# A change to a kernel

A Trainium2 kernel in Tile. Each change is traced through the code before it is run; then its result is given, and at the end why.

## The inputs

From the reference program:

~~~python
D_MODEL = 1024
BATCH = 1
SEQ = 256
DEPTH = 2
N_EVEN = (DEPTH + 1) // 2
N_ODD = DEPTH // 2
N_Q_HEADS = 8
N_KV_HEADS = 2
HEAD_DIM = 64
Q_GROUP = N_Q_HEADS // N_KV_HEADS
WINDOW = 128
ATTN_BLOCK = 128
ALIBI_MAX = 8.0
CONV_WIDTH_B = D_MODEL // 2
CONV_GROUPS_B = 8
CONV_K_B = 3
Q_DIM = N_Q_HEADS * HEAD_DIM
KV_DIM = N_KV_HEADS * HEAD_DIM
EVEN_IN = Q_DIM + 2 * KV_DIM + 3 * CONV_WIDTH_B
EVEN_MIX = Q_DIM + CONV_WIDTH_B
EVEN_SPLITS = (Q_DIM, Q_DIM + KV_DIM, Q_DIM + 2 * KV_DIM, Q_DIM + 2 * KV_DIM + CONV_WIDTH_B, Q_DIM + 2 * KV_DIM + 2 * CONV_WIDTH_B)
LRU_WIDTH = D_MODEL
LRU_HEADS = 8
LRU_HEAD_DIM = LRU_WIDTH // LRU_HEADS
CONV_K_C = 4
LRU_C = 8.0
D_FF = (D_MODEL * 7) // 2
N_EXPERTS = 8
TOP_K = 2
MOE_BLOCK = 128
NORM_EPS = 1e-6
NEG_INF = -1e30
MIX_WIDTH = D_MODEL
FOX_HEADS = MIX_WIDTH // (4 * HEAD_DIM)
MOBA_HEADS = MIX_WIDTH // (4 * HEAD_DIM)
RWKV_HEADS = MIX_WIDTH // (2 * HEAD_DIM)
FOX_WIDTH = FOX_HEADS * HEAD_DIM
RWKV_DECAY_LORA = 64
def setup_inputs(seed=0):
    out = dict(first_inputs(seed))
    for name, value in second_inputs(seed + 1).items():
        if name != "x":
            out[name + "_2"] = value
    return out
def setup_inputs(seed=0):
    import zlib
    import numpy as np
    out = dict(_drawn_inputs(seed))
    spreads = {}
    factors = {'hy_q_gain': 6.197,
     'hy_k_gain': 3.004,
     'rg_gate_a_b': 6.388,
     'rg_gate_x_b': 8.0,
     'ffn1_norm_2': 4.118,
     'mix_norm_2': 2.913,
     'fox_q_gain_2': 8.0,
     'fox_k_gain_2': 8.0,
     'moba_q_gain_2': 8.0,
     'moba_k_gain_2': 8.0,
     'rwkv_k_k_2': 7.026,
     'rwkv_ln_w_2': 6.002,
     'rwkv_ln_b_2': 5.882,
     'xattn_norm_2': 8.0,
     'xattn_mem_norm_2': 8.0,
     'xattn_q_gain_2': 8.0,
     'xattn_k_gain_2': 8.0,
     'ffn2_norm_2': 5.72}
    for name, (base, spread) in spreads.items():
        noise = np.random.default_rng([zlib.crc32(name.encode()), seed]).standard_normal(out[name].shape)
        drawn = base * np.exp(spread * noise) if base else spread * noise
        out[name] = __import__('jax').numpy.asarray(drawn.astype(out[name].dtype))
    for name, factor in factors.items():
        out[name] = (out[name] * factor).astype(out[name].dtype)
    return out
~~~

## The kernel

This version passes the check below. Parts that the changes do not touch are left out, as marked.

~~~python
import math
from contextlib import ExitStack, contextmanager, nullcontext
import concourse.bass as bass
import concourse.tile as tile
from concourse import mybir
FT = mybir.dt.float32
FR = mybir.dt.float32r
I32 = mybir.dt.int32
AF = mybir.ActivationFunctionType
OP = mybir.AluOpType
AX = mybir.AxisListType
P = 128
S = 256
D = 1024
KT = D // P
SLOTS = {"":19,"f":11,"g":14}
FILL = ((2,2,3,1),(4,0,3,1),(4,0,3,1),(4,0,3,1),(4,0,3,1))
FILL0 = 0
RING = 6
AHEAD = 5
SPLIT = 1
WHI = 6
PFILL = (10,6,4,0)
SFILL = 1
XFILL = 3
LG = (4, 4, 4, 4)
LF = (0, 0, 1, 11)
EPS = 1e-6
NEG = -1e30
class Norm:
    def __init__(self, K, x, gcol, raw=False):
        self.K, self.gcol, self.raw = K, gcol, raw
        self.xv = x if callable(x) else lambda b, lo, hi: x[:, b, lo:hi]
        self.hT = []
        self.ss = K.work.tile([P, 2, 2], FT, name="ss", tag="ss", bufs=2)
    def half(self, half):
        K, nc, xv = self.K, self.K.nc, self.xv
        if half == 0 and not self.raw:
            hh, hl = (K.v2(K.ring.tile([P, 2048], FR, name=n, tag="ring")) for n in ("hTh", "hTl"))
            self.hT = [(hh[:, k, :], hl[:, k, :]) for k in range(KT)]
        for kk in range(2):
# ... lines 42 to 49 left out
            for j in range(2):
# ... lines 51 to 55 left out
                nc.scalar.activation(t[0], o, AF.Identity, scale=g)
                nc.vector.scalar_tensor_tensor(t[1], o, g, t[0].bitcast(FT), op0=OP.mult, op1=OP.subtract)
        sq = K.w4("sq")
        for b in range(2):
            nc.scalar.activation(sq, xv(b, half * 512, (half + 1) * 512), AF.Square, accum_out=self.ss[:, half, b:b + 1])
    def stats(self):
        K, nc = self.K, self.K.nc
        v = K.work.tile([P, 2], FT, name="nv", tag="nv", bufs=2)
        nc.vector.tensor_tensor(v, self.ss[:, 0], self.ss[:, 1], op=OP.add)
        nc.vector.tensor_scalar(v, v, 1.0 / D, EPS, op0=OP.mult, op1=OP.add)
        self.v = v
        self.r = K.work.tile([P, 2], FT, name="rstd", tag="rstd", bufs=4)
        K.rsqrt(self.r, v, 2)
    def rows(self):
        K, nc = self.K, self.K.nc
        pr = K.ps("pr", tag="acc")
        for b in range(2):
            nc.tensor.transpose(pr[:, b * P:(b + 1) * P], self.r[:, b:b + 1].to_broadcast([P, P]), K.ident)
        self.rbc = K.work.tile([P, S], FT, name="rbc", tag="rbc", bufs=2)
        nc.vector.tensor_copy(self.rbc, pr[:, :S])
    def start(self, loads):
        K = self.K
# ... lines 78 to 82 left out
        for half in range(2):
            for i, t in enumerate(loads):
                for j in range(t[0][0].shape[-1] // P):
                    for k in range(4 * half, 4 * half + 4):
                        K.mm3(p[i][:, j * S:(j + 1) * S], [u[:, j * P:(j + 1) * P] for u in t[k]], self.hT[k],
                              False, k == KT - 1 and (j + 1) * P == t[0][0].shape[-1])
                if half == 0 and i == 0:
                    self.half(1)
                    self.stats()
        self.rows()
        return p
class Kern:
    def __init__(self, ctx, tc, a):
        self.tc, self.nc, self.a = tc, tc.nc, a
        self.lane = ""
        self.kv, self.aside = {}, {}
        self.table, self.others = None, []
        pool = lambda n, b, **kw: ctx.enter_context(tc.tile_pool(name=n, bufs=b, **kw))
        self.consts = pool("consts", 1)
        self.ring = pool("ring", RING)
        self.whi = pool("whi", WHI)
        self.work = pool("work", 2)
        self.psum = pool("psum", 4, space=bass.MemoryType.PSUM)
    def ps(self, name, dtype=FT, tag="ps", shape=(P, 512)):
        tag = self.lane or tag
        return self.psum.tile(list(shape), dtype, name=name, tag=tag, bufs=2)
    @contextmanager
    def on(self, lane):
        self.lane, old = lane, self.lane
        yield
        self.lane = old
    def fill(self, lane, n=None):
        with self.on(lane):
            while self.aside.get(lane) and n != 0:
                if next(self.aside[lane], self) is self:
                    self.aside[lane] = None
                n = None if n is None else n - 1
    def act(self, out, in_, func, **kw):
        i = self.nc.scalar.activation(out, in_, func, **kw)
        if func in (AF.Exp, AF.Ln):
            if self.table:
                self.behind(i, self.table)
        else:
            self.others.append(i)
    def behind(self, i, before):
        self.tc.add_manual_dep(i.ins, before.ins.name, mybir.DependencyInfo(
            mybir.DependencyClass.NoSync, mybir.DependencyReason.DATA), reason="tables")
    def logs(self):
        self.table = self.nc.scalar.preload_act_table_set("natural_log_exp_and_others")
        for i in self.others:
            self.behind(self.table, i)
        self.others = []
    def wload(self, w, k0, nk, c0, nc_, pieces=1, between=None):
        return self.wsplit(self.wfetch(w, k0, nk, c0, nc_, pieces, between), nk, nc_)
    def wfetch(self, w, k0, nk, c0, nc_, pieces=1, between=None):
        nc = self.nc
        src = w[k0 * P:(k0 + nk) * P, c0:c0 + nc_].rearrange("(k p) c -> p k c", p=P)
        t = self.ring.tile([P, 2048], FT, name="wt", tag="ring")
        tv, q = t[:, :nk * nc_].rearrange("p (k c) -> p k c", c=nc_), nk // pieces
        for i in range(pieces):
            nc.sync.dma_start(tv[:, i * q:(i + 1) * q], src[:, i * q:(i + 1) * q])
            if between and i == 0:
                between()
        return t
    def wsplit(self, t, nk, nc_):
        nc = self.nc
        out = []
        step = max(1, 1024 // nc_)
        for k in range(0, nk, step):
            n = min(step, nk - k)
            h = self.whi.tile([P, 1024], FR, name="wh", tag="whi")
            lo = self.whi.tile([P, 1024], FR, name="wl", tag="wlo")
            m, s = slice(0, n * nc_), slice(k * nc_, (k + n) * nc_)
            nc.scalar.activation(h[:, m], t[:, s], AF.Copy)
            nc.vector.tensor_tensor(lo[:, m], t[:, s], h.bitcast(FT)[:, m], op=OP.subtract)
            out += [[u[:, i * nc_:(i + 1) * nc_] for u in (h, lo)] for i in range(n)]
        return out
    def mm3(self, out, l, r, first, last):
        nc = self.nc
        nc.tensor.matmul(out, l[0], r[0], start=first, stop=False)
        nc.tensor.matmul(out, l[0], r[1], start=False, stop=False)
        nc.tensor.matmul(out, l[1], r[0], start=False, stop=last)
    def setup(self):
        nc, c = self.nc, self.consts
        jp = c.tile([P, P], FT, name="jp")
        nc.gpsimd.iota(jp, pattern=[[1, P]], base=0, channel_multiplier=-1, allow_small_or_imprecise_dtypes=True)
        self.jp = jp
        self.ident = c.tile([P, P], FT, name="ident")
        nc.vector.tensor_scalar(self.ident, jp, 0.0, None, op0=OP.is_equal)
        self.ones = c.tile([P, P], FT, name="ones")
        nc.vector.memset(self.ones, 1.0)
        self.bones = c.tile([P, P], FT, name="bones")
# ... lines 175 to 177 left out
        self.zero = c.tile([1, P], FR, name="zero")
        nc.vector.tensor_scalar(self.zero, jp[0:1, 0:1].to_broadcast([1, P]), 0.0, None, op0=OP.mult)
        self.magic = c.tile([P, 16], I32, name="magic")
        nc.vector.memset(self.magic, 0x5F1FFFF9)
    def pack(self, name, specs, dma):
        nc = self.nc
        st = self.w4("rows", P)
        if any(ap.shape[1] % P and ap.shape[1] != 64 for _, ap in specs):
            nc.gpsimd.memset(st, 0.0)
        col = self.consts.tile([P, sum(len(keys) * -(-ap.shape[1] // P) for keys, ap in specs)], FT, name=name)
        r = 0
        out = {}
        for keys, ap in specs:
# ... lines 191 to 195 left out
            elif n % P == 0:
                dma.dma_start(st[r:r + m * k, :], ap.rearrange("m (k c) -> (m k) c", c=P))
            else:
                for i in range(m):
                    s = r + i * k
# ... lines 201 to 209 left out
    def first_columns(self):
        self.colN = self.pack("colN", [(["norm_mix0", "norm_mix1"], self.a["norm_mix"])], self.nc.sync)
    def block1_columns(self):
        a = self.a
        self.colA = self.pack("colA", [
            (["norm_ffn0", "norm_ffn1"], a["norm_ffn"]),
            ([f"hy_conv{k}" for k in range(3)], a["hy_conv_w"][0]),
            (["hy_q_gain"], a["hy_q_gain"]), (["hy_k_gain"], a["hy_k_gain"])], self.nc.sync)
    def block2_columns(self):
# ... lines 219 to 226 left out
        for key in ("w0", "a0", "k_k", "k_a", "r_k", "ln_w", "ln_b"):
            v = a[f"rwkv_{key}_2"]
            spec.append((two(key), v.rearrange("l h d -> l (h d)") if key == "r_k" else v))
        self.colC = self.pack("colC", spec, self.nc.gpsimd)
    def rsqrt(self, out, v, n, rep=1):
        nc = self.nc
        t = self.work.tile([P, 2, 8], FT, name="nwt", tag="nwt", bufs=4)
        g = self.work.tile([P, 8], I32, name="nwg", tag="nwg", bufs=4)
        nc.vector.tensor_scalar(g[:, :n], v.bitcast(I32), 1, None, op0=OP.arith_shift_right)
        nc.vector.tensor_tensor(g[:, :n], self.magic[:, :n], g[:, :n], op=OP.subtract)
        y = g[:, :n].bitcast(FT)
        for i, (a, b) in enumerate(((1.68191391, -0.703952253), (1.5, -0.5))):
            nc.vector.tensor_tensor(t[:, 0, :n], y, y, op=OP.mult)
            nc.vector.scalar_tensor_tensor(t[:, 0, :n], t[:, 0, :n], b, v, op0=OP.mult, op1=OP.mult)
            o, u = out if i else t[:, 1, :n], t[:, 0, :n]
            if i and rep > 1:
                u, y = (z[:, :, None].to_broadcast([P, n, rep]) for z in (u, y))
            nc.vector.scalar_tensor_tensor(o, u, a, y, op0=OP.add, op1=OP.mult)
            y = o
    def advance(self):
        self.cur = self.subs.pop(0) if self.subs else None
        return next(self.cur) if self.cur else None
    def go(self, x, subs, out):
        self.subs, self.out = subs, out
        n = self.advance()
        n.half(0)
        while self.cur:
            cur = self.cur
            for _ in cur:
                pass
            assert cur is not self.cur
    def store(self, x, h):
        o = self.out.rearrange("(b p) d -> p b d", p=P)
        self.nc.sync.dma_start(o[:, :, h * 512:(h + 1) * 512], x[:, :, h * 512:(h + 1) * 512])
    def out_acc(self):
        t = [self.ps("acc", tag=g) for g in ("f", "f", "g", "g")]
        return [[t[2 * h + b] for h in range(2)] for b in range(2)]
    def out_chunk(self, acc, lhs, w, first):
        for _ in self.out_chunky(acc, lhs, w, first):
            pass
    def out_chunky(self, acc, lhs, w, first):
        for i in range(len(lhs)):
            for b in range(2):
                for h in range(2):
                    self.mm3(acc[b][h], [t[:, b * P:(b + 1) * P] for t in lhs[i]],
                             [u[:, h * 512:(h + 1) * 512] for u in w[i]], first and i == 0, False)
                    yield
    def finish(self, x, acc, lhs, w, scale, first=False):
        nc = self.nc
        n = len(lhs)
        nxt = self.advance()
        def mm(h, b):
            for i in range(n):
                self.mm3(acc[b][h], [t[:, b * P:(b + 1) * P] for t in lhs[i]],
                         [u[:, h * 512:(h + 1) * 512] for u in w[i]], first and i == 0, i == n - 1)
        def add(h, b):
            xv = x[:, b, h * 512:(h + 1) * 512]
            nc.vector.scalar_tensor_tensor(xv, acc[b][h], scale if isinstance(scale, float) else scale[:, b:b + 1], xv,
                                           op0=OP.mult, op1=OP.add)
        for b in range(2):
# ... lines 287 to 289 left out
        if nxt:
            nxt.half(0)
        else:
            self.store(x, 0)
        mm(1, 1)
        for b in range(2):
            add(1, b)
        if not nxt:
            self.store(x, 1)
    def w4(self, name, n=512, dt=FT, bufs=None):
        assert n <= 512
        return self.work.tile([P, n], dt, name=name, tag="s" + self.lane, bufs=SLOTS[self.lane])
    def proj2(self, w, c0, hT, name, load=None, tag="ps"):
        t = load or self.wload(w, 0, KT, c0, 256)
        p = self.ps(name, tag=tag)
        for j in range(2):
            for k in range(KT):
                self.mm3(p[:, j * S:(j + 1) * S], [u[:, j * P:(j + 1) * P] for u in t[k]], hT[k], k == 0, k == KT - 1)
        return p
    def proj2y(self, w, c0, hT, name):
        t = self.wload(w, 0, KT, c0, 256)
        p = self.ps(name)
        for j in range(2):
            for k in range(KT):
                self.mm3(p[:, j * S:(j + 1) * S], [u[:, j * P:(j + 1) * P] for u in t[k]], hT[k], k == 0, k == KT - 1)
                if k % 2:
                    yield
        return p
    def bc2(self, r):
        return r[:, None, :].to_broadcast([P, 2, S])
    @staticmethod
    def v2(t):
        return t.rearrange("p (j s) -> p j s", s=S)
    def split2(self, src, hh, hl):
        self.nc.scalar.activation(hh, src, AF.Copy)
        self.nc.vector.tensor_tensor(hl, src, hh.bitcast(FT), op=OP.subtract)
    def headnorm(self, q, n, width):
        sq = self.w4("hn_sq")
        self.nc.scalar.activation(sq[:, :n * S], q, AF.Square)
        return self.head_rsqrt(sq, n, width, 1.0 / width, EPS)
    def token_rsqrt(self, sq, width, nv):
# ... lines 331 to 333 left out
        for i in range(2 * n):
            nc.tensor.matmul(p[:, i * h:(i + 1) * h], sq[i // 4][:, i % 4 * P:(i % 4 + 1) * P],
                             self.bones[:, 0:P:64] if h == 2 else self.ones[:, 0:1], start=True, stop=True)
        e = self.work.tile([P, 2], FT, name="hn_e", tag="hn_e", bufs=2)
        nc.vector.tensor_scalar(e, nv, EPS, None, op0=OP.mult)
        t = self.work.tile([P, 2 * n * h], FT, name="tn_t", tag="tn_t", bufs=2)
# ... lines 340 to 344 left out
    def head_rsqrt(self, v, n, width, scale, eps, op=OP.add):
# ... lines 346 to 348 left out
        for i in range(2 * n):
            nc.tensor.matmul(p[:, i * h:(i + 1) * h], v[:, i * P:(i + 1) * P],
                             self.bones[:, 0:P:64] if h == 2 else self.ones[:, 0:1], start=True, stop=True)
        t = self.work.tile([P, 8], FT, name="hn_t", tag="hn_t", bufs=4)
        nc.vector.tensor_scalar(t[:, :m], p[:, :m], scale, eps, op0=OP.mult, op1=op)
        if h == 1:
            self.rsqrt(t[:, :m], t[:, :m], m)
        else:
            self.rsqrt(v[:, :n * S].rearrange("p (m c) -> p m c", c=width), t[:, :m], m, width)
        for i in range(2 * n):
            l = t[:, i:i + 1].to_broadcast([P, P]) if h == 1 else v[:, i * P:(i + 1) * P]
            nc.tensor.transpose(p[:, i * P:(i + 1) * P], l, self.ident)
        return p[:, :n * S]
    def ffn(self, x, gcol, wg, g0, wu, u0, wd, F, scale, hooks={}):
        nc = self.nc
        n = Norm(self, x, gcol())
        load = lambda c: [self.wload(wg, 0, KT, g0 + c, 256), self.wload(wu, 0, KT, u0 + c, 256)]
        t = load(0)
        yield n
# ... lines 368 to 370 left out
        if scale != 1.0:
            rs = self.work.tile([P, 2], FT, name="rs", tag="rs", bufs=2)
            nc.vector.tensor_scalar(rs, r, scale, None, op0=OP.mult)
        acc = None
        prev = None
        for c in range(0, F, 256):
            if c:
                t = load(c)
                p = [self.proj2(None, 0, n.hT, "pg", t[i]) for i in range(2)]
            t1 = self.v2(self.w4("ft1"))
            nc.vector.tensor_tensor(t1, self.v2(p[0]), self.bc2(rbc), op=OP.mult)
            self.act(t1, t1, AF.Silu)
            hid = self.mul_split(p[1], t1.rearrange("p j s -> p (j s)"))
            if c // 256 in hooks:
                hooks[c // 256]()
            if prev is not None:
                acc = acc or self.out_acc()
                self.out_chunk(acc, prev, self.wload(wd, (c - 256) // P, 2, 0, D), c == 256)
            prev = [[u[:, j * S:(j + 1) * S] for u in hid] for j in range(2)]
        self.finish(x, acc, prev, self.wload(wd, (F - 256) // P, 2, 0, D), rs)
    def mul_split(self, a, b):
        nc = self.nc
        t = self.w4("ms")
        nc.vector.tensor_tensor(t, a, b, op=OP.mult)
        hh = self.w4("msh", dt=FR)
        hl = self.w4("msl", dt=FR)
        nc.scalar.activation(hh, t, AF.Copy)
        nc.vector.tensor_tensor(hl, t, hh.bitcast(FT), op=OP.subtract)
        return hh, hl
    def outproj(self, x, parts, scale):
        acc = self.out_acc()
        for i, (lhs, w) in enumerate(parts[:-1]):
            self.out_chunk(acc, lhs, w(), i == 0)
        self.finish(x, acc, parts[-1][0], parts[-1][1](), scale, len(parts) == 1)
    def attn4(self, *args, **kw):
        g = self.attn4y(*args, **kw)
        while True:
            try:
                next(g)
            except StopIteration as e:
                return e.value
    def attn4y(self, Q, K, V, bias, sink=None, extra=None, y=None):
        nc = self.nc
        y = y or (self.w4("ayh", dt=FR), self.w4("ayl", dt=FR))
        S_, P_ = [None] * 4, [None] * 4
        def scores(h):
# ... lines 417 to 426 left out
            sm = self.work.tile([P, 4, 2], FT, name="at_m", tag="at_m", bufs=4)
# ... lines 428 to 443 left out
        def transposed(h):
            pp = self.ps("pp", tag="acc")
            for i in range(3):
                nc.tensor.transpose(pp[:, i * P:(i + 1) * P], S_[h][:, i * P:(i + 1) * P], self.ident)
            P_[h] = self.w4("at_pt", 384)
            nc.scalar.activation(P_[h], pp[:, :384], AF.Copy)
        def values(t):
            yp = self.ps("yp", tag="acc")
            for b in range(2):
                for kb in range(b + 1):
                    for hh in range(2):
                        i = b + kb
                        nc.tensor.matmul(yp[hh * 64:hh * 64 + 64, b * P:(b + 1) * P], V(t, hh, kb),
                                         P_[2 * t + hh][:, i * P:(i + 1) * P], start=kb == 0, stop=kb == b)
            self.split2(yp[:, :S], *[u[:, t * S:(t + 1) * S] for u in y])
# ... lines 459 to 463 left out
    def tok_major(self, v, n, name):
        nc = self.nc
        out = self.w4(name, 2 * n * P)
        o = out.rearrange("p (b c) -> p b c", b=2)
        for b in range(2):
            p = self.ps("tm", tag="acc")
            for t in range(n):
                nc.tensor.transpose(p[:, t * P:(t + 1) * P], v[:, t * S + b * P:t * S + (b + 1) * P], self.ident)
            nc.scalar.activation(o[:, b], p[:, :n * P], AF.Copy)
        return o
    def hybrid(self, x, second):
# ... lines 475 to 480 left out
        C = self.colA
# ... lines 482 to 490 left out
        sinks = self.work.tile([P, 8], FT, name="sinks", tag="sinks", bufs=1)
        nc.gpsimd.dma_start(sinks, a["hy_sinks"][0:1].to_broadcast([P, 8]))
        gq = self.work.tile([P, 1], FT, name="gq", tag="gq", bufs=1)
# ... lines 494 to 508 left out
        def query(pr):
            q1 = qn[pr]
            nc.vector.tensor_tensor(self.v2(q1), self.v2(pq[pr]), self.bc2(rbc), op=OP.mult)
            rq = self.headnorm(q1, 2, 64)
            nc.vector.scalar_tensor_tensor(q1, q1, gq, rq, op0=OP.mult, op1=OP.mult)
        def attention(pr):
            def bias(s, sp, t, hh):
                h = 4 * pr + 2 * t + hh
                nc.vector.scalar_tensor_tensor(s, dn, 2.0 ** -(h + 1), sp, op0=OP.mult, op1=OP.add)
            return self.attn4y(lambda t: qn[pr][:, t * S:(t + 1) * S], lambda t: kd[:, pr * S:(pr + 1) * S],
                               lambda t, hh, b: vt[:, b, pr * 64:pr * 64 + 64], bias,
                               sink=lambda t, hh: sinks[:, 4 * pr + 2 * t + hh:4 * pr + 2 * t + hh + 1], y=ys[pr])
# ... lines 521 to 532 left out
        def attend(pr):
            out[pr] = yield from attention(pr)
        self.aside["g"], self.aside["f"] = attend(0), attend(1)
        def step(k=None):
            for lane in "gf":
                self.fill(lane, k)
# ... lines 539 to 564 left out
    def lru_setup(self):
# ... lines 566 to 571 left out
        c = self.consts.tile([P, 2, 8], FT, name="lruc")
        t = self.work.tile([P, 5, 8], FT, name="lrut", tag="lrut", bufs=1)
# ... lines 574 to 588 left out
    def lru(self, x):
# ... lines 590 to 596 left out
        TS = lambda j: slice(j * S, (j + 1) * S)
        Y = []
        def gates():
            for pr in range(4):
                p = yield from self.proj2y(w, pr * 256, hT, "py")
                Y.append(self.w4("lru_y"))
                nc.vector.tensor_tensor(self.v2(Y[pr]), self.v2(p), self.bc2(rbc), op=OP.mult)
        self.aside = {"f": self.memory(0) if "mem_2" in a else None, "g": gates()}
        G = [self.wload(a[f"rg_gate_{k}_w"][0].rearrange("h i j -> (h i) j"), 0, KT, 0, P) for k in "ax"]
        XC, RG, IG = [], [], []
# ... lines 607 to 630 left out
        TH = []
# ... lines 632 to 641 left out
        last = [nc.scalar.activation(th, th, AF.Sqrt, scale=-1.0) for th in TH][-1]
        for lane in "gf":
            self.fill(lane)
        parts = []
        for pr in range(4):
# ... lines 647 to 652 left out
            nc.vector.tensor_tensor_scan(XC[pr], aa, th, 0.0, op0=OP.mult, op1=OP.add)
            self.behind(nc.scalar.activation(Y[pr], Y[pr], AF.Gelu_apprx_tanh), last)
            y = self.mul_split(Y[pr], XC[pr])
            parts.append(([[u[:, TS(j)] for u in y] for j in range(2)], lambda pr=pr: self.wload(wo, 2 * pr, 2, 0, D)))
        self.outproj(x, parts, 1.0)
    NE = 8
    FE = 3584
    def moe_setup(self):
        nc, c = self.nc, self.consts
        self.iota = c.tile([P, P], FT, name="iota")
        nc.gpsimd.iota(self.iota, pattern=[[1, P]], base=0, channel_multiplier=0, allow_small_or_imprecise_dtypes=True)
        self.desc = c.tile([P, 2, 8], FT, name="desc")
        nc.gpsimd.iota(self.desc, pattern=[[0, 2], [-1, 8]], base=8, channel_multiplier=0,
                       allow_small_or_imprecise_dtypes=True)
        self.wr = c.tile([P, KT, self.NE], FT, name="wr")
        nc.gpsimd.dma_start(self.wr, self.a["moe_router"][0].rearrange("(k p) e -> p k e", p=P))
    def route(self, x, n):
# ... lines 670 to 673 left out
        small = lambda n, k=8: self.work.tile([P, 2, k], FT, name="r_" + n, tag="r_" + n, bufs=1)
# ... lines 675 to 694 left out
        e = small("e", 1)
        nc.vector.tensor_tensor(e, m[:, :, 1:2], m[:, :, 0:1], op=OP.subtract)
        nc.scalar.activation(e, e, AF.Exp)
        nc.vector.tensor_scalar(g[:, :, 1:2], e, 1.0, None, op0=OP.add)
        nc.vector.reciprocal(g[:, :, 0:1], g[:, :, 1:2])
        nc.vector.tensor_tensor(g[:, :, 1:2], e, g[:, :, 0:1], op=OP.mult)
        M, G = small("M"), small("G")
# ... lines 702 to 705 left out
        before = self.w4("before", P)
        nc.vector.tensor_scalar(before, self.jp, 0.0, None, op0=OP.is_gt)
# ... lines 708 to 713 left out
        most = self.work.tile([P, 1], FT, name="most", tag="most", bufs=1)
        nc.vector.tensor_tensor(tot[:, 1], tot[:, 0], tot[:, 1], op=OP.add)
        nc.vector.tensor_reduce(most, tot[:, 1], axis=AX.X, op=OP.max)
        nc.vector.tensor_tensor(rk, rk, p[:, 0:16].rearrange("p (b e) -> p b e", b=2), op=OP.add)
        nc.vector.tensor_tensor(rk[:, 1], rk[:, 1], tot[:, 0], op=OP.add)
        mi = self.work.tile([P, 1], I32, name="mosti", tag="mosti", bufs=1)
        nc.vector.tensor_copy(mi, most)
        self.G, self.rank, self.most = G, rk, mi
        xs = []
        for b in range(2):
            xs.append([])
            for h in range(2):
                hi = self.w4("xsh", dt=FR)
                nc.scalar.activation(hi, x[:, b, h * 512:(h + 1) * 512], AF.Identity, scale=r[:, b:b + 1])
                xs[b].append(hi)
        self.xs, self.xr = xs, r
    def lows(self, x):
        xs = []
        for b in range(2):
            xs.append([])
            for h in range(2):
                lo = self.w4("xsl", dt=FR)
                self.nc.vector.scalar_tensor_tensor(lo, x[:, b, h * 512:(h + 1) * 512], self.xr[:, b:b + 1],
                                                    self.xs[b][h].bitcast(FT), op0=OP.mult, op1=OP.subtract)
                xs[b].append((self.xs[b][h], lo))
        return xs
    def pair(self, e0, off, gcol, xs):
        nc = self.nc
        oh = []
        for b in range(2):
            o = self.w4("oneh", 256, dt=FR)
            for i in range(2):
                nc.vector.tensor_scalar(o[:, i * P:(i + 1) * P], self.iota, float(off),
# ... lines 747 to 750 left out
        for kk in range(KT // 2):
            p = self.ps("pxg", tag="f")
            for j in range(2):
                k = 2 * kk + j
                n = 0
                for b in range(2):
                    for part in range(2):
                        nc.tensor.matmul(p[:, j * S:(j + 1) * S], xs[b][k // 4][part][:, (k % 4) * P:(k % 4 + 1) * P],
                                         oh[b], start=n == 0, stop=n == 3)
                        n += 1
            hi, lo = self.w4("xgh", dt=FR), self.w4("xgl", dt=FR)
            for j in range(2):
                k = 2 * kk + j
                sl = slice(j * S, (j + 1) * S)
                nc.scalar.activation(hi[:, sl], p[:, sl], AF.Identity, scale=gcol[:, k:k + 1])
                nc.vector.scalar_tensor_tensor(lo[:, sl], p[:, sl], gcol[:, k:k + 1], hi.bitcast(FT)[:, sl],
                                               op0=OP.mult, op1=OP.subtract)
                xg.append((hi[:, sl], lo[:, sl]))
        p = self.ps("pot", tag="f")
        for i in range(2):
            for b in range(2):
                nc.tensor.transpose(p[:, (i * 2 + b) * P:(i * 2 + b + 1) * P], oh[b].bitcast(FT)[:, i * P:(i + 1) * P],
                                    self.ident)
        t = self.w4("onehT", dt=FR)
        nc.scalar.activation(t, p, AF.Copy)
        oT = [t[:, :256], t[:, 256:]]
        p = self.ps("pgs", tag="f")
# ... lines 778 to 780 left out
                                 self.G[:, b, e0 + i:e0 + i + 1], start=b == 0, stop=b == 1)
        gs = self.work.tile([P, 2], FT, name="gs", tag="gs", bufs=2)
        nc.vector.tensor_copy(gs, p[:, :2])
        return xg, gs, oT
    def expert(self, x, e, xg, gs, oT, end, ahead):
        nc, a = self.nc, self.a
        wg, wu, wd = (a[n][0, e] for n in ("moe_w_gate", "moe_w_up", "moe_w_down"))
        i = e % 2
        lhs = [[u[:, i * P:(i + 1) * P] for u in t] for t in xg]
        ya, prev = None, None
        for c in range(0, self.FE + 512, 512):
            if c < self.FE:
                pg, pu = self.ps("pg"), self.ps("pu")
                for q, w in ((pg, wg), (pu, wu)):
                    for kh in range(2):
                        t = ahead.pop(0) if ahead else self.wfetch(w, 4 * kh, 4, c, 512)
                        t = t if isinstance(t, list) else self.wsplit(t, 4, 512)
                        for k in range(4):
                            self.mm3(q, lhs[4 * kh + k], t[k], kh + k == 0, 4 * kh + k == KT - 1)
                s = self.w4("es")
                self.act(s, pg, AF.Silu)
                nc.vector.tensor_tensor(s, pu, s, op=OP.mult)
                pt = self.ps("pt", tag="acc")
                for j in range(4):
                    nc.tensor.transpose(pt[:, j * P:(j + 1) * P], s[:, j * P:(j + 1) * P], self.ident)
                hid = self.w4("eh", dt=FR), self.w4("el", dt=FR)
                self.split2(pt, *hid)
            if prev is not None:
                if ya is None:
                    ya = [self.ps("ya", tag="g") for _ in range(2)]
                k0 = (c - 512) // P
                for kh in range(2):
                    t = self.wload(wd, k0 + 2 * kh, 2, 0, D)
                    for h in range(2):
                        for k in range(2):
                            kt = k0 + 2 * kh + k
                            self.mm3(ya[h], [u[:, (2 * kh + k) * P:(2 * kh + k + 1) * P] for u in prev],
                                     [u[:, h * 512:(h + 1) * 512] for u in t[k]], kt == 0, kt == self.FE // P - 1)
            prev = hid
        nxt = None
        for h in range(2):
            y = self.w4("yh", dt=FR), self.w4("yl", dt=FR)
            nc.scalar.activation(y[0], ya[h], AF.Identity, scale=gs[:, i:i + 1])
            nc.vector.scalar_tensor_tensor(y[1], ya[h], gs[:, i:i + 1], y[0].bitcast(FT), op0=OP.mult, op1=OP.subtract)
            for b in range(2):
                p = self.ps("psc", tag="f")
# ... lines 827 to 829 left out
                nc.vector.tensor_tensor(xv, p, xv, op=OP.add)
            if end and h == 0:
                nxt = self.advance()
                if nxt:
                    nxt.half(0)
            if end and not nxt:
                self.store(x, h)
    def experts(self, x, off, gcol, end, ahead):
        xs = []
        def inputs():
            if not xs:
                with self.on(""):
                    xs.extend(self.lows(x))
            return xs
        for e0 in range(0, self.NE, 2):
            with self.on("g") if e0 // 2 % 2 else nullcontext():
                t = self.pair(e0, off, gcol, inputs)
            for i in range(2):
                self.expert(x, e0 + i, *t, end and e0 + i == self.NE - 1, ahead)
    def moe(self, x):
        gcol = self.colA["norm_ffn1"]
        n = Norm(self, x, gcol, raw=True)
        yield n
        ahead = [self.wfetch(self.a[("moe_w_gate", "moe_w_up")[i // 2 % 2]][0, 0], i % 2 * 4, 4, i // 4 * 512, 512)
                 for i in range(AHEAD)]
        self.route(x, n)
        ahead[:SPLIT] = [self.wsplit(t, 4, 512) for t in ahead[:SPLIT]]
        most = self.nc.values_load(self.most[0:1, 0:1], min_val=0, max_val=S)
        with self.tc.If(most > P):
            ts = [u[:, :1].bitcast(FT) for t in ahead[:SPLIT] for j in (0, 2) for u in t[j]] + ahead[SPLIT:]
            kept = self.work.tile([1, len(ts)], FT, name="kept", tag="kept", bufs=1)
# ... lines 861 to 864 left out
    def block2_setup(self):
        nc, c = self.nc, self.consts
        px = self.w4("px", P, dt=I32).rearrange("p (i c) -> p i c", c=32)
        nc.gpsimd.iota(px[:, 0], pattern=[[0, 32]], base=0, channel_multiplier=1)
        nc.gpsimd.iota(px[:, 1], pattern=[[1, 32]], base=0, channel_multiplier=0)
        self.diag2 = c.tile([P, 2], I32, name="diag2")
# ... lines 871 to 877 left out
        for m in (1, 2, 4, 8, 16):
            t = c.tile([P, 32], I32, name=f"lvl{m}")
            w = self.work.tile([P, 32], FT, name="lw", tag="lw", bufs=2)
            nc.vector.tensor_tensor(w, pf[:, 0], pf[:, 1], op=OP.is_lt if m == 1 else OP.is_gt)
            nc.vector.scalar_tensor_tensor(w, pf[:, 2], float(m), w, op0=OP.is_ge, op1=OP.mult)
            nc.vector.scalar_tensor_tensor(t, pf[:, 2], float(2 * m), w, op0=OP.is_lt, op1=OP.mult)
            self.lvl.append(t)
        self.eye32 = c.tile([P, 32], FT, name="eye32")
        nc.vector.tensor_scalar(self.eye32, pf[:, 2], 0.0, None, op0=OP.is_equal)
        self.reset = c.tile([P, S], FT, name="reset")
        nc.vector.memset(self.reset, 1.0)
        nc.vector.memset(self.reset[:, 0:S:64], 0.0)
        self.mask3 = c.tile([P, 3, P], FT, name="mask3")
# ... lines 891 to 893 left out
        self.sel = c.tile([P, 4], FT, name="sel")
# ... lines 895 to 898 left out
    def rope_setup(self):
# ... lines 900 to 909 left out
        fcol = self.work.tile([P, 1], FT, name="fcol", tag="fcol", bufs=1)
# ... lines 911 to 924 left out
        self.sin = c.tile([P, S], FT, name="sin")
        self.cos = c.tile([P, S], FT, name="cos")
# ... lines 927 to 930 left out
        self.rotm = c.tile([P, P], FT, name="rotm")
# ... lines 932 to 936 left out
    def memory(self, l):
        nc, a, C = self.nc, self.a, self.colB
        wkv = a["xattn_w_kv_2"][l]
        mt = self.ring.tile([P, 2048], FT, name="mem", tag="ring").rearrange("p (b d) -> p b d", b=2)
# ... lines 941 to 957 left out
        for kh in range(2):
# ... lines 959 to 970 left out
    def xattn(self, x, l):
# ... lines 972 to 982 left out
        gq = self.work.tile([P, 1], FT, name="xgq", tag="xgq", bufs=1)
# ... lines 984 to 990 left out
        def scores(h):
# ... lines 992 to 996 left out
            sm = self.work.tile([P, 3, 2], FT, name="x_m", tag="x_m", bufs=4)
# ... lines 998 to 1007 left out
        def transposed(h):
            pp = self.ps("xpp", tag="g")
            for b in range(2):
                for kb in range(2):
                    nc.tensor.transpose(pp[:, kb * S + b * P:kb * S + (b + 1) * P],
                                        S_[h][:, b * S + kb * P:b * S + (kb + 1) * P], self.ident)
            P_[h] = self.w4("xpt")
            nc.scalar.activation(P_[h], pp, AF.Copy)
        def values(pr):
            yp = self.ps("xyp")
            for j in range(2):
                h = 2 * pr + j
                for kb in range(2):
                    nc.tensor.matmul(yp[:, j * S:(j + 1) * S], vs[kb][:, h * P:(h + 1) * P],
                                     P_[h][:, kb * S:(kb + 1) * S], start=kb == 0, stop=kb == 1)
            y = self.w4("xyh", dt=FR), self.w4("xyl", dt=FR)
            self.split2(yp, *y)
            parts.append(([[u[:, j * S:(j + 1) * S] for u in y] for j in range(2)],
                          lambda: self.wload(wo, 2 * pr, 2, 0, D)))
# ... lines 1027 to 1032 left out
    Z_FOX, Z_MOBA, Z_RWKV = 0, 772, 1540
    def softmax_heads(self, l, hT, rbc, c0, qg, kg, rope, bias=None, extra=None, sums=None):
        nc = self.nc
        w = self.a["mix_w_in_2"][l]
        g8 = self.work.tile([P, 1], FT, name="g8", tag="g8", bufs=2)
# ... lines 1038 to 1062 left out
            def bias(s, sp, t, hh):
                nc.vector.tensor_tensor(s, sp, mk, op=OP.add)
        return self.attn4y(lambda t: q[:, t * S:(t + 1) * S], lambda t: k[:, t * S:(t + 1) * S],
                           lambda t, hh, b: vt[:, b, t * P + hh * 64:t * P + hh * 64 + 64], bias, extra=extra)
    def fox(self, l, hT, rbc):
# ... lines 1068 to 1075 left out
        fb = self.work.tile([4, 1], FT, name="fb", tag="fb", bufs=2)
# ... lines 1077 to 1079 left out
        ct = self.work.tile([P, 2, 4], FT, name="fct", tag="fct", bufs=2)
        nc.vector.tensor_tensor(z, p[:4, :S], rbc[:4], op=OP.mult)
        def sums():
            nc.vector.tensor_scalar(z, z, fb, None, op0=OP.add)
            nc.vector.scalar_tensor_tensor(u, z, -1.0, z, op0=OP.mult, op1=OP.max)
            self.act(u, u, AF.Exp, scale=-1.0)
            self.act(u, u, AF.Ln, bias=1.0)
            nc.vector.scalar_tensor_tensor(z, z, 0.0, u, op0=OP.min, op1=OP.subtract)
            nc.vector.tensor_tensor_scan(c[:4], self.ones[:4, 0:1].to_broadcast([4, S]), z, 0.0, op0=OP.mult, op1=OP.add)
            nc.vector.tensor_copy(c[64:68], c[:4])
            p = self.ps("pct", tag="acc")
            for b in range(2):
                nc.tensor.transpose(p[:, b * 4:b * 4 + 4], c[:4, b * P:(b + 1) * P], self.ident[:4, :4])
            nc.vector.tensor_copy(ct, p[:, :8].rearrange("p (b h) -> p b h", b=2))
        mk = self.mask3.rearrange("p i k -> p (i k)")
        def extra(o, t, hh, b):
            r = slice(hh * 64, hh * 64 + 4)
            nc.tensor.matmul(o, self.sel[r, 2 * t + hh:2 * t + hh + 1].to_broadcast([4, P]), c[r, :(b + 1) * P],
                             start=True, stop=False)
        def bias(s, sp, t, hh):
            h = 2 * t + hh
            for b in range(2):
                o = slice(b * P, b * P + (b + 1) * P)
                nc.vector.scalar_tensor_tensor(s[:, o], sp[:, o], ct[:, b, h:h + 1], mk[:, o], op0=OP.add, op1=OP.add)
        return (yield from self.softmax_heads(l, hT, rbc, self.Z_FOX, C[f"fox_q{l}"], C[f"fox_k{l}"], False, bias, extra,
                                              sums))
    def moba(self, l, hT, rbc):
        C = self.colB
        return (yield from self.softmax_heads(l, hT, rbc, self.Z_MOBA, C[f"moba_q{l}"], C[f"moba_k{l}"], True))
    def rwkv_small(self, l):
        nc, a, C = self.nc, self.a, self.colC
        d = {}
        om = self.work.tile([P, 24], FT, name="om", tag="om", bufs=2)
# ... lines 1113 to 1121 left out
    def rwkv(self, l, hT, rbc, plo, pk0, done):
# ... lines 1123 to 1125 left out
        V = nc.vector
        mu, om = C[f"mu{l}"], d["om"]
        pc = lambda key, i: C[f"{key}{l}"][:, i:i + 1]
        HALF = lambda i: slice(i * 64, i * 64 + 64)
        TS = lambda j: slice(j * S, (j + 1) * S)
        def shifted(p, n, m0, name, rows=P):
            z, f = self.w4(name + "z"), self.w4(name)
            for j in range(n):
                V.tensor_tensor(z[:rows, TS(j)], p[:rows, TS(j)], rbc[:rows], op=OP.mult) if n == 1 else None
            if n == 2:
                V.tensor_tensor(self.v2(z), self.v2(p), self.bc2(rbc), op=OP.mult)
            for j in range(n):
                i = m0 + j
                nc.scalar.activation(f[:rows, TS(j)], z[:rows, TS(j)], AF.Identity, scale=om[:rows, i:i + 1])
                o = f[:rows, j * S + 1:(j + 1) * S]
                V.scalar_tensor_tensor(o, z[:rows, j * S:(j + 1) * S - 1], mu[:rows, i:i + 1], o, op0=OP.mult, op1=OP.add)
            return f
        pk1 = self.proj2(w, z0 + 768, hT, "pk", tag="f")
        lo = shifted(plo, 1, 12, "lo")
        self.act(lo[:64, :S], lo[:64, :S], AF.Tanh)
        self.fill("g", PFILL[0])
        def key(tp, p):
            k = shifted(p, 2, 4 + 2 * tp, "k")
            sq = self.w4("kksq")
            for j in range(2):
                nc.scalar.activation(sq[:, TS(j)], k[:, TS(j)], AF.Square, scale=pc("k_k", 2 * tp + j))
            return k, self.head_rsqrt(sq, 2, 64, 1.0, 1e-24, OP.max)
# ... lines 1153 to 1168 left out
        cmid = self.work.tile([P, 4, 2], FT, name="cmid", tag="cmid", bufs=2)
        cend = self.work.tile([P, 4, 2], FT, name="cend", tag="cend", bufs=2)
# ... lines 1171 to 1193 left out
        BE, KA, KS = [], [], []
        AR = [self.w4("ar").rearrange("p (b i s) -> p b i s", b=2, i=2) for _ in range(4)]
# ... lines 1196 to 1219 left out
        def rest():
# ... lines 1221 to 1236 left out
            g2 = self.ring.tile([P, 2, 512], FT, name="g2", tag="ring")
# ... lines 1238 to 1264 left out
        vt = lambda t, hh, b: VT[t // 2][:, b, (t % 2) * P + hh * 64:(t % 2) * P + hh * 64 + 64]
        def gram(lst, i, name, also=None, tag="acc", lane=""):
            res = []
            for hh in range(2):
# ... lines 1269 to 1287 left out
        GRP = [slice(g * 32, g * 32 + 32) for g in range(4)]
# ... lines 1289 to 1293 left out
        ND = pair("ND")
        def first(hh, tp, p):
            us = slice(4 * tp, 4 * tp + 4)
            for r in GRP:
                nc.scalar.activation(u3(ND[hh])[r, us], p.rearrange("p (n s) -> p n s", n=4)[r, :, r], AF.Copy)
            if tp:
                V.copy_predicated(u3(T2_[hh]), self.lvl[0][:, None, :].to_broadcast([P, 8, 32]), u3(ND[hh]))
                V.transpose(TI[hh], T2_[hh])
        NT = gram(BE, 0, "gN", first)
        nt = lambda t, hh, b: NT[hh][t // 2][:, t % 2, b]
        tb = [(u, u // 2, u % 2) for u in range(8)]
        for m in range(1, 5):
            n = 2 ** m
            cols = lambda x_: x_.rearrange("p (u q s c) -> p u q s c", s=2, c=n, u=x_.shape[-1] // 32)[:, :, :, 0, :]
            X = pair("X")
# ... lines 1309 to 1326 left out
        X = pair("X")
        TT = [self.w4("TT") for _ in range(2)]
# ... lines 1329 to 1371 left out
        GB = [gram_b(0)]
# ... lines 1373 to 1385 left out
        for b in range(2):
            R = self.w4("R")
# ... lines 1388 to 1418 left out
            if b == 0:
# ... lines 1420 to 1425 left out
                fac = self.work.tile([P, 4, 1], FT, name="fac", tag="fac", bufs=2)
# ... lines 1427 to 1476 left out
        def softmaxes():
            done["fox"] = yield from (yield from self.fox(l, hT, rbc))
            done["moba"] = yield from (yield from self.moba(l, hT, rbc))
            with self.on(""):
                done["acc"] = self.out_acc()
            for i, (name, k0) in enumerate((("fox", 0), ("moba", 6))):
                yield from self.out_chunky(done["acc"], done[name], ld(k0)(), i == 0)
# ... lines 1484 to 1486 left out
        for lane in "gf":
# ... lines 1488 to 1490 left out
STAGES = {
# ... lines 1492 to 1505 left out
def NEEDS(stages):
    base = {"norm_mix", "norm_ffn", "hy_conv_w", "hy_q_gain", "hy_k_gain"}
    if any("_" in s for s in stages):
        base |= set(BLOCK2)
    return sorted(base | {n for s in stages for n in STAGES[s.split("_")[0]]})
def build(tc, a, out, stages):
    with ExitStack() as ctx:
        K = Kern(ctx, tc, a)
        nc = tc.nc
        x = K.work.tile([P, 2, D], FT, name="x", tag="x", bufs=1)
        def load(h):
            nc.sync.dma_start(x[:, :, h * 512:(h + 1) * 512],
                              a["x"][0].rearrange("(b p) d -> p b d", p=P)[:, :, h * 512:(h + 1) * 512])
# ... lines 1519 to 1560 left out
ORDER = ["hybrid", "ffn0", "lru", "moe", "f1_0", "mix_0", "xa_0", "f2_0", "f1_1", "mix_1", "xa_1", "f2_1"]
def kernel(**inputs):
# ... lines 1563 to 1567 left out
    for name in NEEDS(ORDER) + ["x"]:
        v = np.ascontiguousarray(inputs[name])
        arrays[f"in_{name}"] = v
        aps[name] = nc.dram_tensor(f"in_{name}", v.shape, mybir.dt.from_np(v.dtype), kind="ExternalInput").ap()
    out = nc.dram_tensor("out", (1, S, D), FT, kind="ExternalOutput").ap()
# ... lines 1573 to 1577 left out
~~~

## The check

Each version is built for the chip and then run in the instruction-level simulator with its race detector on. The run must end, and the outputs must be finite and agree with the reference within bounds. A version can fail by a data race, a semaphore race, a deadlock, NaN or inf, wrong values, a read of memory that it has not written, or a refusal by the build. The simulator fills memory that was never written with NaN and refuses most reads of bytes that still belong to an earlier tile. Tile gives a tile its slot at its first write; tiles of one tag take their slots in the order in which the code first writes them, while other ready work may be reordered; a deadlock over slots is found when the kernel is built.

## Change 1, to the kernel above

~~~diff
--- before.py
+++ after.py
@@ -119,6 +119,7 @@
                 n = None if n is None else n - 1
     def act(self, out, in_, func, **kw):
         i = self.nc.scalar.activation(out, in_, func, **kw)
+        self.last_act = i
         if func in (AF.Exp, AF.Ln):
             if self.table:
                 self.behind(i, self.table)
@@ -126,7 +127,7 @@
             self.others.append(i)
     def behind(self, i, before):
         self.tc.add_manual_dep(i.ins, before.ins.name, mybir.DependencyInfo(
-            mybir.DependencyClass.NoSync, mybir.DependencyReason.DATA), reason="tables")
+            mybir.DependencyClass.NoSync, mybir.DependencyReason.DATA), reason="order")
     def logs(self):
         self.table = self.nc.scalar.preload_act_table_set("natural_log_exp_and_others")
         for i in self.others:
@@ -144,7 +145,7 @@
             if between and i == 0:
                 between()
         return t
-    def wsplit(self, t, nk, nc_):
+    def wsplit(self, t, nk, nc_, after=None):
         nc = self.nc
         out = []
         step = max(1, 1024 // nc_)
@@ -153,8 +154,12 @@
             h = self.whi.tile([P, 1024], FR, name="wh", tag="whi")
             lo = self.whi.tile([P, 1024], FR, name="wl", tag="wlo")
             m, s = slice(0, n * nc_), slice(k * nc_, (k + n) * nc_)
-            nc.scalar.activation(h[:, m], t[:, s], AF.Copy)
-            nc.vector.tensor_tensor(lo[:, m], t[:, s], h.bitcast(FT)[:, m], op=OP.subtract)
+            i = nc.scalar.activation(h[:, m], t[:, s], AF.Copy)
+            j = nc.vector.tensor_tensor(lo[:, m], t[:, s], h.bitcast(FT)[:, m], op=OP.subtract)
+            if after and k == after[0]:
+                for own, first in ((i, after[1]), (j, after[2])):
+                    if first is not None:
+                        self.behind(own, first)
             out += [[u[:, i * nc_:(i + 1) * nc_] for u in (h, lo)] for i in range(n)]
         return out
     def mm3(self, out, l, r, first, last):
@@ -296,9 +301,10 @@
             add(1, b)
         if not nxt:
             self.store(x, 1)
-    def w4(self, name, n=512, dt=FT, bufs=None):
+    def w4(self, name, n=512, dt=FT, lane=None):
         assert n <= 512
-        return self.work.tile([P, n], dt, name=name, tag="s" + self.lane, bufs=SLOTS[self.lane])
+        lane = self.lane if lane is None else lane
+        return self.work.tile([P, n], dt, name=name, tag="s" + lane, bufs=SLOTS[lane])
     def proj2(self, w, c0, hT, name, load=None, tag="ps"):
         t = load or self.wload(w, 0, KT, c0, 256)
         p = self.ps(name, tag=tag)
@@ -723,7 +729,7 @@
         for b in range(2):
             xs.append([])
             for h in range(2):
-                hi = self.w4("xsh", dt=FR)
+                hi = self.w4("xsh", dt=FR, lane="f")
                 nc.scalar.activation(hi, x[:, b, h * 512:(h + 1) * 512], AF.Identity, scale=r[:, b:b + 1])
                 xs[b].append(hi)
         self.xs, self.xr = xs, r
@@ -732,7 +738,7 @@
         for b in range(2):
             xs.append([])
             for h in range(2):
-                lo = self.w4("xsl", dt=FR)
+                lo = self.w4("xsl", dt=FR, lane="f" if b + h < 2 else None)
                 self.nc.vector.scalar_tensor_tensor(lo, x[:, b, h * 512:(h + 1) * 512], self.xr[:, b:b + 1],
                                                     self.xs[b][h].bitcast(FT), op0=OP.mult, op1=OP.subtract)
                 xs[b].append((self.xs[b][h], lo))
@@ -787,19 +793,21 @@
         wg, wu, wd = (a[n][0, e] for n in ("moe_w_gate", "moe_w_up", "moe_w_down"))
         i = e % 2
         lhs = [[u[:, i * P:(i + 1) * P] for u in t] for t in xg]
-        ya, prev = None, None
+        ya, prev, mul = None, None, None
         for c in range(0, self.FE + 512, 512):
             if c < self.FE:
                 pg, pu = self.ps("pg"), self.ps("pu")
                 for q, w in ((pg, wg), (pu, wu)):
                     for kh in range(2):
                         t = ahead.pop(0) if ahead else self.wfetch(w, 4 * kh, 4, c, 512)
-                        t = t if isinstance(t, list) else self.wsplit(t, 4, 512)
+                        late = (2, None, mul) if q is pg and kh == 0 and mul is not None else None
+                        t = t if isinstance(t, list) else self.wsplit(t, 4, 512, late)
                         for k in range(4):
                             self.mm3(q, lhs[4 * kh + k], t[k], kh + k == 0, 4 * kh + k == KT - 1)
                 s = self.w4("es")
                 self.act(s, pg, AF.Silu)
-                nc.vector.tensor_tensor(s, pu, s, op=OP.mult)
+                silu = self.last_act
+                mul = nc.vector.tensor_tensor(s, pu, s, op=OP.mult)
                 pt = self.ps("pt", tag="acc")
                 for j in range(4):
                     nc.tensor.transpose(pt[:, j * P:(j + 1) * P], s[:, j * P:(j + 1) * P], self.ident)
@@ -810,7 +818,7 @@
                     ya = [self.ps("ya", tag="g") for _ in range(2)]
                 k0 = (c - 512) // P
                 for kh in range(2):
-                    t = self.wload(wd, k0 + 2 * kh, 2, 0, D)
+                    t = self.wsplit(self.wfetch(wd, k0 + 2 * kh, 2, 0, D), 2, D, (0, silu, None) if kh and c < self.FE else None)
                     for h in range(2):
                         for k in range(2):
                             kt = k0 + 2 * kh + k
~~~

### Trace

1. The hunks, in order.
   - `act` stores its instruction in `self.last_act`.
   - `behind` changes only a reason string.
   - `wsplit` gains `after`, keeps the ScalarE copy `i` and the VectorE subtract `j`, and may add edges to them (tags `whi` and `wlo`).
   - `w4` drops `bufs` and gains `lane`, which picks the tag `"s"+lane` and its slot count.
   - `route` moves the four `xsh` tiles to tag `sf`.
   - `lows` moves the `xsl` tiles with `b + h < 2` to `sf`.
   - `expert` adds `mul`, `silu` and `late`, and hands edges to two kinds of `wsplit` call.
   - No PSUM tag, shape, index or semaphore is written by hand.

2. Does `w4` still give every caller the same tile? With `lane=None`, the line `lane = self.lane if lane is None else lane` gives the old tag. The empty string is a real lane and is not lost, because the test is `is None`. The old `bufs` argument was unused in the body. No printed caller passes it; the calls on left-out lines cannot be checked.

3. The sizes in `sf`. `xsh` and `xsl` are [128, 512] float32r, 2048 bytes per partition. Lane `f` already takes full-width tiles through `w4` (for example the `sq` that `half` makes for `memory` under `fill`), and `assert n <= 512` bounds them. `SLOTS["f"]` stays 11, so the pool does not grow.

4. The count in `sf` during the mixture stage. `route` writes hi for (0,0), (0,1), (1,0), (1,1): four tiles. `lows` writes lo for (0,0), (0,1), (1,0) in `sf`, since their sums are 0, 1, 1. The one for (1,1) has sum 2 and goes to `None`, which is lane `""` because `inputs` runs under `self.on("")`. So 7 of 11 slots are taken and one of 19 in `s`, where the old code held eight in `s`. Pressure in `s` falls by seven.

5. Is something else alive in `sf` at that moment? `lru` sets `self.aside` with `"f": self.memory(0)` and drains both lanes with `for lane in "gf": self.fill(lane)` before its output projection. Working tiles of that generator are therefore issued before `moe` writes `xsh`. Results of `memory(0)` kept for `xattn` may also be `w4` tiles in `sf`; lines 941 to 970, which decide that, are left out. The reads shown are `vs[kb][:, h * P:(h + 1) * P]` for `kb` 0 and 1, at most one 512-wide tile each. If the keys took two tiles as well, that is four, and 4 + 7 = 11 would fit exactly. More than four would make the seventh `xs` tile wait for `xattn`, which comes after the experts, and that would be a slot deadlock. The printed lines do not show more than four, nor do they prove four.

6. Does any other code of `moe` need an `sf` slot while the seven are held? `pair` runs in lane `""` or `"g"`. Its `tag="f"` calls are `ps` calls in the PSUM pool, a different pool. `expert` uses `w4("es")`, `"eh"`, `"yh"` in lane `""`. `nxt.half(0)` asks `w4("sq")` in the current lane, which is `""` there. No printed `fill` runs inside the experts. So nothing in the printed code asks `sf` for a slot and then blocks a reader of `xs`.

7. A second `experts` call under the `If` is on left-out lines (861 to 864). Each call has its own `xs = []`, so each makes three `sf` lows and one `s` low. A first call's lows are last read by its `pair(6, ...)`, before a second call writes new ones. The count stays 7, because the hi tiles are the same four.

8. Do the matmuls read written bytes? `xs[b].append((self.xs[b][h], lo))` still pairs the same hi with its lo. `activation(hi, ...)` fills all 512 columns and `scalar_tensor_tensor(lo, ...)` reads `self.xs[b][h].bitcast(FT)` after it. Operands are SBUF with the same engines as before, and Tile tracks the accesses whatever the tag.

9. The `late` edge. For the gate weight, `wsplit(t, 4, 512, late)` has step 1024 // 512 = 2, so `k` is 0 then 2, and `after[0]` = 2 meets the second piece. `after[1]` is None and is skipped; `after[2]` is `mul`.
   - At c = 0 `mul` is None, so there is no edge.
   - At c = 512 the second lo subtract goes behind the multiply of c = 0.
   - At c = 3072, the last trip with gates, it goes behind that of c = 2560.
   - At c = 3584 = FE the branch is skipped.
   Both ends are VectorE, in queue order, which the Trainium skill states is strict FIFO for VectorE; a NoSync edge is only an ordering and both read through data edges that Tile tracks itself.

10. Could this edge close a cycle? `mul(c)` needs `pu(c)`, whose splits come earlier in the code, and `es` written by Silu. The held subtract belongs to c + 512. The `wlo` ring has 6 slots and its tiles are first written in code order, so the multiply never needs a later `wlo` tile. The PSUM `ps` tag has two buffers, `pg` and `pu`; releasing `pu(c)` needs `mul(c)`, again earlier code. All edges point backward.

11. The down-projection edge. `wsplit(wfetch(wd, ..., 2, 0, D), 2, D, (0, silu, None))` has step 1, so k = 0 matches and the ScalarE copy goes behind `silu`. The condition is `kh and c < self.FE`. At c = 512, kh = 1, `silu` is the Silu of c = 512, written above it. At c = 0 `prev` is None, so the block is skipped. At c = 3584 the condition gives None. The name is therefore always bound, and `silu` needs only gate matmuls of the same trip. `prev` for this projection comes from the trip before. No backward wait appears.

12. Is `last_act` the Silu? `self.act(s, pg, AF.Silu)` is immediately followed by the read. The `i` inside `wsplit` is rebound only within the comprehension's own scope, after use. The `i = e % 2` of `expert` is a separate local. Replacing `wload` by `wsplit(wfetch(...))` is its definition, with `pieces=1`.

13. Is an edge ever drawn across the `If`? `mul` and `silu` are locals of one `expert` call, and `mul` starts at None each time. The split of `ahead` in `moe` passes no `after`. Both ends of each edge thus lie in one block.

14. Weighing. The edges all run backward in the code on one engine, and the data paths are unchanged. The riskiest new access is the seventh `sf` tile, the lo of (1,0): `SLOTS["f"]` = 11 leaves four slots for anything kept by `memory(0)`, whose lines are unseen. A deadlock at build would be the first failure if that is too few. The printed lines point to a fit, so the forecast is that the version passes.

Verdict before the run: it passes the check (chance of passing: 82 in 100).

### Result

The version passed the check. It also gave the right result on a Trainium2 chip.

## Why change 1 passed

A near version deadlocked:

~~~text
DeadlockException: Deadlock detected!
Tile es_5385 (needed by I-5386, InstActivation from kernel.py::121) is waiting for a slot of tag 's' of pool 'work' (bufs=19); all of that tag's slots are held by eh_5291, el_5292, onehT_5184, xgh_5128, xgh_5143, xgh_5158, xgh_5173, xgl_5129, xgl_5144, xgl_5159, xgl_5174, xsh_5065, xsh_5067, xsh_5069, xsh_5071, xsl_5111, xsl_5113, xsl_5115, xsl_5117.
Tile wt_5467 (needed by I-5468, InstDMACopy from kernel.py::144) is waiting for a slot of tag 'ring' of pool 'ring' (bufs=6); all of that tag's slots are held by wt_4958, wt_4960, wt_4962, wt_4964, wt_5421, wt_5445.
[cut]
~~~

From that version to this one:

~~~diff
--- before.py
+++ after.py
@@ -302,7 +302,8 @@
         if not nxt:
             self.store(x, 1)
-    def w4(self, name, n=512, dt=FT, bufs=None):
+    def w4(self, name, n=512, dt=FT, lane=None):
         assert n <= 512
-        return self.work.tile([P, n], dt, name=name, tag="s" + self.lane, bufs=SLOTS[self.lane])
+        lane = self.lane if lane is None else lane
+        return self.work.tile([P, n], dt, name=name, tag="s" + lane, bufs=SLOTS[lane])
     def proj2(self, w, c0, hT, name, load=None, tag="ps"):
         t = load or self.wload(w, 0, KT, c0, 256)
@@ -729,5 +730,5 @@
             xs.append([])
             for h in range(2):
-                hi = self.w4("xsh", dt=FR)
+                hi = self.w4("xsh", dt=FR, lane="f")
                 nc.scalar.activation(hi, x[:, b, h * 512:(h + 1) * 512], AF.Identity, scale=r[:, b:b + 1])
                 xs[b].append(hi)
@@ -738,5 +739,5 @@
             xs.append([])
             for h in range(2):
-                lo = self.w4("xsl", dt=FR)
+                lo = self.w4("xsl", dt=FR, lane="f" if b + h < 2 else None)
                 self.nc.vector.scalar_tensor_tensor(lo, x[:, b, h * 512:(h + 1) * 512], self.xr[:, b:b + 1],
                                                     self.xs[b][h].bitcast(FT), op0=OP.mult, op1=OP.subtract)
~~~

The easiest place to break is the edge in the down-projection. For `kh` = 1 and `c < self.FE`, `(0, silu, None)` puts the ScalarE copy of the first `wd` piece behind that trip's Silu. The Silu is the first write of `es`, so it needs an `s` slot. At c = 512 the previous trip's `eh` and `el` are still held until the down-projection's matmuls read them, and the `kh` = 1 matmuls need that copy.

In the near version the message lists 19 holders: `eh` and `el` (2), `onehT` (1), `xgh` and `xgl` (8), `xsh` and `xsl` (8). That equals `SLOTS[""]`, so `es_5385` waits for `eh`/`el`, they wait for the matmuls, the matmuls for the copy, and the copy for the Silu. By id count, `wt_5421` is likely that `kh` = 1 tile.

`lane="f"` on `xsh` and `lane="f" if b + h < 2 else None` on `xsl` move seven tiles out. Twelve remain, `es` is the thirteenth, and the cycle cannot form. The kernel before the change has the same eight tiles in `s`, but no edge: its down-projection can run first and free `eh` and `el`. The rule, one slot per live tile and a wait when all are held, is in the message.

The trace in hindsight. The forecast was right, but the cycle that the moved tiles prevent was not found. Step 11 is false: "`silu` needs only gate matmuls of the same trip". It also needs an `s` slot for `es`, and with `xs` left in `s` all 19 are held, two by tiles whose last readers stand behind this very copy. Step 14 carries the same gap: "The riskiest new access is the seventh `sf` tile". The near run shows the riskier thing is the Silu edge against the `s` count. Step 4 counted "Pressure in `s` falls by seven" correctly without linking it to the edge. Step 5 rested on left-out lines; the clean build settles that `sf` has room. Steps 2 and 7 also met left-out lines.

To carry over. When an ordering edge holds an instruction behind the first write of a tile, count that tile's tag at that moment: if every slot is held and none is freed without work behind the held instruction or that first write, the build deadlocks.
